# A change to a kernel

A Trainium2 kernel in raw Bass. Each change is traced through the code before it is run; then its result is given, and at the end why.

## The inputs

From the reference program:

~~~python
D_MODEL = 1024
BATCH = 1
SEQ = 1024
DEPTH = 2
PLE_DIM = 256
N_HEADS_DIFF = 4
DIFF_HEAD_DIM = 128
DIFF_HALF = DIFF_HEAD_DIM // 2
N_HEADS_FOX = 4
FOX_HEAD_DIM = 128
DIFF_W = N_HEADS_DIFF * DIFF_HEAD_DIM
FOX_W = N_HEADS_FOX * FOX_HEAD_DIM
MIX_W_EVEN = DIFF_W + FOX_W
EVEN_IN = 3 * DIFF_W + 3 * FOX_W + N_HEADS_FOX
Q_BLOCK = 128
GLA_HEADS = 4
GLA_DK = (D_MODEL // 2) // GLA_HEADS
GLA_DV = D_MODEL // GLA_HEADS
GLA_LOWRANK = 16
GLA_GATE_NORM = 16.0
GLA_CHUNK = 64
MIX_W_ODD = GLA_HEADS * GLA_DV
ODD_IN = 2 * GLA_HEADS * GLA_DK + 2 * GLA_HEADS * GLA_DV + GLA_LOWRANK
D_FF = 4 * D_MODEL
EPS = 1e-6
N_EVEN = (DEPTH + 1) // 2
N_ODD = DEPTH // 2
kernel_name = "hybrid_diff_fox_gla_trunk"
_drawn_inputs = setup_inputs
def setup_inputs(seed: int = 0) -> dict:
    key = jax.random.key(seed)
    ks = jax.random.split(key, 32)
    def nrm(k, shape, scale):
        return jax.random.normal(k, shape, jnp.float32) * scale
    def gain(k, shape):
        return 1.0 + 0.02 * jax.random.normal(k, shape, jnp.float32)
    return {
        "x": nrm(ks[0], (BATCH, SEQ, D_MODEL), 1.0),
        "p": nrm(ks[1], (DEPTH, BATCH, SEQ, PLE_DIM), 1.0),
        "norm_mix": gain(ks[2], (DEPTH, D_MODEL)),
        "norm_mlp": gain(ks[3], (DEPTH, D_MODEL)),
        "norm_ple": gain(ks[4], (DEPTH, D_MODEL)),
        "norm_final": gain(ks[5], (D_MODEL,)),
        "even_w_in": nrm(ks[6], (N_EVEN, D_MODEL, EVEN_IN), D_MODEL ** -0.5),
        "even_b_f": jax.random.uniform(ks[7], (N_EVEN, N_HEADS_FOX), jnp.float32, 1.0, 4.0),
        "lam_q1": nrm(ks[8], (N_EVEN, DIFF_HALF), 0.1),
        "lam_k1": nrm(ks[9], (N_EVEN, DIFF_HALF), 0.1),
        "lam_q2": nrm(ks[10], (N_EVEN, DIFF_HALF), 0.1),
        "lam_k2": nrm(ks[11], (N_EVEN, DIFF_HALF), 0.1),
        "diff_subln": gain(ks[12], (N_EVEN, DIFF_HEAD_DIM)),
        "even_w_o": nrm(ks[13], (N_EVEN, MIX_W_EVEN, D_MODEL), MIX_W_EVEN ** -0.5),
        "odd_w_in": nrm(ks[14], (N_ODD, D_MODEL, ODD_IN), D_MODEL ** -0.5),
        "odd_w_gk": nrm(ks[15], (N_ODD, GLA_LOWRANK, GLA_HEADS * GLA_DK), GLA_LOWRANK ** -0.5),
        "odd_b_gk": nrm(ks[16], (N_ODD, GLA_HEADS * GLA_DK), 0.1),
        "gla_onorm": gain(ks[17], (N_ODD, GLA_DV)),
        "odd_w_o": nrm(ks[18], (N_ODD, MIX_W_ODD, D_MODEL), MIX_W_ODD ** -0.5),
        "w_up": nrm(ks[19], (DEPTH, D_MODEL, D_FF), D_MODEL ** -0.5),
        "w_down": nrm(ks[20], (DEPTH, D_FF, D_MODEL), D_FF ** -0.5),
        "w_ple_gate": nrm(ks[21], (DEPTH, D_MODEL, D_MODEL), D_MODEL ** -0.5),
        "w_ple_proj": nrm(ks[22], (DEPTH, PLE_DIM, D_MODEL), PLE_DIM ** -0.5),
    }
def setup_inputs(seed=0):
    import zlib
    import numpy as np
    out = dict(_drawn_inputs(seed))
    spreads = {}
    factors = {'norm_ple': 49.634,
     'norm_final': 7.282,
     'lam_k1': 8.0,
     'lam_q2': 8.0,
     'diff_subln': 5.114,
     'odd_b_gk': 3.101,
     'gla_onorm': 30.901,
     'norm_mlp': 2.786}
    for name, (base, spread) in spreads.items():
        noise = np.random.default_rng([zlib.crc32(name.encode()), seed]).standard_normal(out[name].shape)
        drawn = base * np.exp(spread * noise) if base else spread * noise
        out[name] = __import__('jax').numpy.asarray(drawn.astype(out[name].dtype))
    for name, factor in factors.items():
        out[name] = (out[name] * factor).astype(out[name].dtype)
    return out
~~~

## The kernel

This version passes the check below. Parts that the changes do not touch are left out, as marked.

~~~python
from contextlib import ExitStack
import concourse.bass as bass
from concourse import mybir
from concourse.alu_op_type import AluOpType as ALU
F32 = mybir.dt.float32
F32R = mybir.dt.float32r
I32 = mybir.dt.int32
ACT = mybir.ActivationFunctionType
AX = mybir.AxisListType.X
ds = bass.ds
P = 128
D = 1024
SEQ = 1024
KT = D // P
# ... lines 15 to 21 stand in the diff
DK = 128
DV = 256
LOWRANK = 16
# ... lines 25 to 30 left out
LOW_ROW = 32
GATE_ROWS = LOW_ROW + DIFF_HEADS
# ... lines 33 to 39 stand in the diff
GROUPS = [1 if i < 4 else 2 for i in range(NQT)]
GROUPS_HEAD = sum(GROUPS)
class Share:
    def __init__(self, counts, units):
        left = KT * units - sum(counts)
        assert left >= 0, left
# ... lines 46 to 59 left out
class Idx:
# ... lines 61 to 66 left out
    def times(self, m):
        return Idx(self.c * m, [(k * m, r) for k, r in self.terms])
# ... lines 69 to 74 left out
    def at(self, add=0):
        v = self.c + add
        for k, r in self.terms:
            v = r * k + v
        return v
    def cols(self, n, scale=None, add=0):
        s = self.times(n if scale is None else scale)
        return ds(s.at(add), n)
class Chain:
    def __init__(self, eng, sem):
        self.eng, self.sem, self.base, self.n = eng, sem, Idx(0), 0
# ... lines 86 to 92 left out
    def leave(self, iterations, steps):
        assert self.n == steps, (self.n, steps)
        base, n = self.saved
# ... lines 96 to 116 stand in the diff
    with ctx:
        def overlay(*groups):
# ... lines 119 to 128 left out
        def sem(name):
            return ctx.enter_context(nc.semaphore(name))
# ... lines 131 to 138 stand in the diff
             ("pt_hi", [P, NQT, 256], F32R), ("pt_lo", [P, NQT, 256], F32R),
             ("v_t", [P, SEQ], F32), ("c_row", [P, SEQ], F32),
             ("q_raw", [P, SEQ], F32), ("k_raw", [P, SEQ], F32)],
            [("o_below", [P, 7, SEQ], F32), ("lmask_built", [P, 8, P], F32)],
            [("o_raw1", [P, KT, SEQ], F32),
             ("dec", [P, SEQ], F32), ("lev", [P, SEQ], F32), ("att", [P, SEQ], F32),
# ... lines 145 to 147 left out
        b_hi, b_lo, o_raw, pt_hi, pt_lo = m["b_hi"], m["b_lo"], m["o_raw"], m["pt_hi"], m["pt_lo"]
# ... lines 149 to 162 left out
        wraw = sb("wraw", [P, 2, KT, P])
        whi = sb("whi", [P, 2, KT, P], F32R)
        wlo = sb("wlo", [P, 2, KT, P], F32R)
        rstd = sb("rstd", [P, SEQ])
        m = overlay([("sumsq", [P, 2, HALF], F32)],
                    [("q2_rest", [P, SEQ], F32R)])
        sumsq, q2_rest = m["sumsq"], m["q2_rest"]
        m = overlay([("zt", [P, 2, HALF], F32), ("zs", [P, 2, HALF], F32)],
                    [("cm", [P, SEQ], F32R), ("q1_rest", [P, SEQ], F32R)])
        zt, zs, cm, q1_rest = m["zt"], m["zs"], m["cm"], m["q1_rest"]
        ones = sb("ones", [P, P])
# ... lines 174 to 179 stand in the diff
        gcol = sb("gcol", [P, 7 * KT])
        colc = sb("colc", [P, 64])
# ... lines 182 to 193 left out
        EPSC = 60
        MARK = 50
# ... lines 196 to 201 stand in the diff
        x_hi_ready, x_lo_ready = sem("x_hi_ready"), sem("x_lo_ready")
        sq_ready, sq_added = sem("sq_ready"), sem("sq_added")
# ... lines 204 to 221 left out
        h_loaded = [sem("h_loaded0"), sem("h_loaded1")]
        h_spilled, p_loaded, out_stored = sem("h_spilled"), sem("p_loaded"), sem("out_stored")
# ... lines 224 to 229 stand in the diff
                                                         sem("lev_sum"), sem("lev_done"))
        ktok_in, ktok_sum, ktok_ready = sem("ktok_in"), sem("ktok_sum"), sem("ktok_ready")
# ... lines 232 to 242 left out
        def state_c(c):
# ... lines 244 to 249 stand in the diff
        def _(sp):
            def load_panel(p):
                if not (isinstance(p.at(), int) and p.at() < 2):
                    sp.wait_ge(w_lo_ready, p.at(-1))
                sp.dma_start(wraw[:, p.parity].rearrange("p k m -> p (k m)"),
                             panels[p.cols(1)].rearrange("a p n -> p (a n)")).then_inc(w_loaded[p.parity], 16)
            def load_panels(first, count):
                if count % 2:
                    load_panel(Idx(first))
                    first, count = first + 1, count - 1
                with sp.Fori(0, count // 2) as i:
                    for s in range(2):
                        load_panel(Idx(first + s, [(2, i)]))
            for layer, st in enumerate(PLAN):
# ... lines 264 to 283 left out
                def residual(o, first):
                    src = x_t if layer == 0 else h_dram
                    for s in range(2):
                        if not (first and layer == 0):
                            sp.wait_ge(h_loaded[s], (o.half() + 4 * layer).times(16).at())
                        sp.dma_start(h[:, (o + s).cols(1)].rearrange("p a n -> p (a n)"),
                                     src[(o + s).cols(1)].rearrange("a p n -> p (a n)")).then_inc(h_loaded[s], 16)
# ... lines 291 to 297 stand in the diff
                        sp.wait_ge(final_ready, (KT - FINAL_GP) * half + o + 2)
                    else:
                        sp.wait_ge(final_gp, FINAL_GP * half + o - (KT - FINAL_GP) + 2)
                    sp.dma_start(out_t[o:o + 2, :, half_cols(half)].rearrange("a p n -> p a n"),
                                 h[:, o:o + 2, half_cols(half)]).then_inc(out_stored, 16)
            sp.wait_ge(out_stored, 16 * KT)
        @block.tensor
        def _(pe):
            def product(out, hi_w, lo_w, hi_x, lo_x, start, stop):
                nc.tensor.matmul(out, hi_w, hi_x, start=start, stop=False, skip_group_check=True)
                nc.tensor.matmul(out, hi_w, lo_x, start=False, stop=False, skip_group_check=True)
                return nc.tensor.matmul(out, lo_w, hi_x, start=False, stop=stop, skip_group_check=True)
# ... lines 310 to 314 left out
            def unit(p, half, hi, lo, x_base=None, k_order=range(KT), places=range(KT), half_major=False):
# ... lines 316 to 321 left out
                for n in places:
# ... lines 323 to 325 left out
                    last = product(gemm_ps[:, half], whi[:, s, k], wlo[:, s, k],
# ... lines 327 to 329 left out
            def panel(p, hi, lo, x_base=None, norm=None, k_order=range(KT), begun=0, half_major=False):
                for half in range(2):
                    unit(p, half, hi, lo, x_base, k_order, range(begun, KT), half_major)
                    if norm is not None and half == 0:
                        norm_sums(norm)
# ... lines 335 to 342 left out
            def stage(p, count, hi, lo, x_base=None, norm=None, k_order=range(KT), begun=0, half_major=False):
                if x_base is not None:
                    for s in range(2):
                        first = s == 0
                        panel(p + s, hi, lo, x_base if first else None, norm if first else None,
                              k_order if first else range(KT), begun if first else 0, half_major)
                    p, count = p + 2, count - 2
                with pe.Fori(0, count // 2) as i:
                    for s in range(2):
                        panel(p + Idx(s, [(2, i)]), hi, lo)
# ... lines 353 to 443 left out
            def gla_head(hd, share, first, v_panel, following):
# ... lines 445 to 478 left out
                for c in range(NQT):
# ... lines 480 to 487 left out
                    for t in range(2):
                        out = s_ps[:, c % 2, t * P:(t + 1) * P]
                        last = nc.tensor.matmul(out, v_tok[:, c, t * P:(t + 1) * P], att[:, cs], start=True,
                                                stop=(c == 0))
                        if c >= 1:
                            last = nc.tensor.matmul(out, state_c(c - 1)[:, t * P:(t + 1) * P], q_dec[:, cs],
# ... lines 494 to 500 left out
                for half in range(2):
                    last = nc.tensor.matmul(s_ps[:, 0, half_cols(half)], ones[:], dec[:, half_cols(half)],
                                            start=True, stop=True)
                last.then_inc(on_sum, 1)
                fill(20)
            def rest_of_layer(layer):
# ... lines 507 to 522 stand in the diff
                    s = p % 2
                    pe.wait_ge(w_lo_ready, p + 1)
                    if j == 0:
                        pe.wait_ge(p_lo_ready, layer + 1)
# ... lines 527 to 529 left out
                    for e in range(2):
# ... lines 531 to 534 left out
                        for b in range(2):
                            for k in range(2):
                                o = k * HALF + (2 * e + b) * P
                                last = product(s_ps[:, 1 - e, half_cols(b)], wh[:, o:o + P], wl[:, o:o + P],
# ... lines 539 to 589 left out
        def _(gp):
# ... lines 591 to 648 left out
            for layer, st in enumerate(PLAN):
                if layer == 1:
                    gp.wait_ge(h_spilled, 16 * KT)
                    gp.wait_ge(x_lo_ready, st["x_mix"] + 16)
                    gp.wait_ge(masks_stored, 16)
                    gp.dma_start(lmask[:].rearrange("p a n -> p (a n)"), m_dram).then_inc(masks_loaded, 16)
                    with gp.Fori(0, GLA_HEADS) as hd:
# ... lines 656 to 661 stand in the diff
                def spill(o):
                    gp.wait_ge(h_ready, o.times(2).at(2))
                    gp.dma_start(h_dram[o.cols(1)].rearrange("a p n -> p (a n)"),
                                 h[:, o.cols(1)].rearrange("p a n -> p (a n)")).then_inc(h_spilled, 16)
                all_squares(st["norm"] + 3, spill if layer == 0 else None)
            for half in range(2):
                gp.wait_ge(norm_root, 2 * 6 + half + 1)
# ... lines 669 to 674 left out
        def _(act):
            steps = Chain(act, a_step)
            A = nc.scalar.activation
            eps = colc[:, EPSC:EPSC + 1]
            def w_hi(p):
                if p.at() is not None and isinstance(p.at(), int) and p.at() >= PANELS:
                    return
                act.wait_ge(w_loaded[p.parity], p.half().times(16).at(16))
                if not (isinstance(p.at(), int) and p.at() < 2):
                    act.wait_ge(unit_ready, p.times(2).at(-2))
                A(whi[:, p.parity], wraw[:, p.parity], ACT.Copy).then_inc(w_hi_ready, 1)
            def finish(n, o, half, next_hi):
                a = o.times(2) + (16 * n + half)
                src = h[:, o.cols(1), half_cols(half)].rearrange("p a n -> p (a n)")
                if not (isinstance(a.at(), int) and a.at() < 2):
                    act.wait_ge(sq_added, a.at(-1))
                A(zs[:, half], src, ACT.Square).then_inc(sq_ready, 1)
                if next_hi is not None:
                    A(next_hi[:, o.cols(1), half_cols(half)].rearrange("p a n -> p (a n)"), src, ACT.Copy,
                      scale=gcol[:, o.cols(1, add=KT * n)]).then_inc(x_hi_ready, 1)
# ... lines 695 to 805 left out
            def gla_head(hd, share, first, following):
# ... lines 807 to 831 left out
                for t, dst in enumerate((dec, lev)):
                    last = A(dst[:], o_raw1[:, (hd.times(2) + t).cols(1)].rearrange("p a n -> p (a n)"), ACT.Square)
# ... lines 834 to 842 left out
            def pairs(count, body):
                with act.Fori(0, count // 2) as i:
                    for s in range(2):
                        body(Idx(s, [(2, i)]))
            def rest_of_layer(layer):
                st = PLAN[layer]
                def wo(o):
                    for half in range(2):
                        act.wait_ge(unit_free, (o + st["wo"]).times(2).at(half + 1))
                        finish(st["norm"] + 1, o, half, b_hi)
# ... lines 853 to 878 stand in the diff
                def sigmoid(p, o, half):
                    act.wait_ge(unit_free, p.times(2).at(half + 1))
                    act.wait_ge(sq_added, (o.times(2) + (16 * (st["norm"] + 3) + half)).at(-1))
                    A(zs[:, half], zt[:, half], ACT.Sigmoid).then_inc(sig_ready, 1)
                def finish_gated(o, half):
                    act.wait_ge(h_ready, o.times(2).at(16 * layer + half + 1))
# ... lines 885 to 964 left out
        def _(dve):
            steps = Chain(dve, v_step)
            V = nc.vector
            def w_lo(p):
                if isinstance(p.at(), int) and p.at() >= PANELS:
                    return
                dve.wait_ge(w_hi_ready, p.at(1))
                V.tensor_tensor(wlo[:, p.parity], wraw[:, p.parity], whi[:, p.parity],
                                ALU.subtract).then_inc(w_lo_ready, 1)
            def tile_of(t, o, half):
                return t[:, o.cols(1), half_cols(half)].rearrange("p a n -> p (a n)")
            def split_lo(n, o, half, x, hi, lo):
                dve.wait_ge(x_hi_ready, x.at(1))
                V.scalar_tensor_tensor(tile_of(lo, o, half), tile_of(h, o, half), gcol[:, o.cols(1, add=KT * n)],
                                       tile_of(hi, o, half), ALU.mult, ALU.subtract).then_inc(x_lo_ready, 1)
            def norm_scale(n):
                dve.wait_ge(norm_root, 2 * n + 2)
            def bank(half, rows=P):
                return gemm_ps[0:rows, half]
# ... lines 984 to 1166 left out
            def gla_head(hd, share, first, following):
# ... lines 1168 to 1248 left out
                for t in range(2):
                    o = o_raw1[:, (hd.times(2) + t).cols(1)].rearrange("p a n -> p (a n)")
                    last = V.tensor_tensor(o, o, dec[:], ALU.mult)
                steps.link(last)
                take(len(share.counts))
            def pairs(count, body, links=0):
                with dve.Fori(0, count // 2) as i:
                    steps.enter(i, links)
                    for s in range(2):
                        body(Idx(s, [(2, i)]))
                    steps.leave(count // 2, links)
            def rest_of_layer(layer):
                st = PLAN[layer]
                def wo(o):
                    for half in range(2):
                        u = (o + st["wo"]).times(2) + half
                        if half == 0:
                            dve.wait_ge(h_loaded[o.parity], (o.half() + 4 * layer).times(16).at(16))
                        dve.wait_ge(unit_ready, u.at(1))
                        V.tensor_tensor(tile_of(h, o, half), bank(half), tile_of(h, o, half),
                                        ALU.add).then_inc(unit_free, 1)
                        split_lo(st["norm"] + 1, o, half, o.times(2) + (st["x_mlp"] + half), b_hi, b_lo)
# ... lines 1271 to 1301 stand in the diff
                norm_scale(n - 1)
                def gate_in(p, half):
                    dve.wait_ge(unit_ready, p.times(2).at(half + 1))
                    V.tensor_tensor(zt[:, half], bank(half), rstd[:, half_cols(half)], ALU.mult).then_inc(unit_free, 1)
# ... lines 1306 to 1435 left out
def kernel(**inputs):
# ... lines 1437 to 1439 left out
    a = {k: np.asarray(v) for k, v in inputs.items()}
    def panel(w):
        k, n = w.shape
        return w.reshape(k // P, P, n // P, P).transpose(2, 1, 0, 3).reshape(n // P, P, -1)
    def padded(w):
# ... lines 1445 to 1455 stand in the diff
    even, odd = a["even_w_in"][0], a["odd_w_in"][0]
    W = DIFF_HEADS * P
    cols = lambda w, c: panel(w[:, c:c + P])
    stream = [panel(padded(twice(even[:, 6 * W:])))]
# ... lines 1460 to 1467 left out
    def gate(hd):
        g = 4 * W + hd * DV
        return [cols(odd, g), cols(odd, g + P)]
    stream += vqk(0) + vqk(1) + gate(0) + vqk(2) + gate(1) + vqk(3) + gate(2) + gate(3)
    stream += layer_tail(a["odd_w_o"][0], 1)
    gains = [g for i in range(2) for g in (a["norm_mix"][i], a["norm_mlp"][i], a["norm_ple"][i])]
    arrays = {
# ... lines 1475 to 1480 stand in the diff
        "g_sub": a["diff_subln"].reshape(P, 1),
        "w_gk": a["odd_w_gk"][0],
        "b_gk": a["odd_b_gk"].reshape(GLA_HEADS, DK).T,
        "g_on": a["gla_onorm"].reshape(2, P).T,
# ... lines 1485 to 1490 left out
    args.append(nc.dram_tensor("out_t", [KT, P, SEQ], F32, kind="ExternalOutput").ap())
# ... lines 1492 to 1495 left out
~~~

## The check

Each version is built for the chip and then run in the instruction-level simulator with its race detector on. The run must end, and the outputs must be finite and agree with the reference within bounds. A version can fail by a data race, a semaphore race, a deadlock, NaN or inf, wrong values, a read of memory that it has not written, or a refusal by the build. The simulator fills memory that was never written with NaN and refuses most reads of bytes that still belong to an earlier tile.

## Change 1, to the kernel above

~~~diff
--- before.py
+++ after.py
@@ -15,7 +15,11 @@
 HALF = SEQ // 2
 NQT = SEQ // P
 FF = 4 * D
-CHUNKS = FF // D
+CHUNKS = FF // HALF
+UPS = HALF // P
+FOLDED = CHUNKS - 1
+PAIRS = KT // 2
+BLOCKS = 7
 HEADS = 8
 DIFF_HEADS = 4
 GLA_HEADS = 4
@@ -33,7 +37,7 @@
 SUB_LAG = DIFF_HEADS
 O_ORDER = [0, 1, 2, 4, 5, 6, 3, 7]
 PANELS_MIX = 1 + 3 * HEADS
-PANELS_MLP = 2 * KT * CHUNKS
+PANELS_MLP = UPS * CHUNKS + PAIRS
 PANELS_LAYER = PANELS_MIX + KT + PANELS_MLP + 4 + KT
 PANELS = 2 * PANELS_LAYER
 FINAL_GP = 2
@@ -96,21 +100,34 @@
         self.base, self.n = base, n + iterations * steps
 def plan_layer(layer):
     p0 = layer * PANELS_LAYER
-    x0 = layer * 128
+    x0 = layer * 64
     s = dict(mix=p0, heads=p0 + 1, wo=p0 + PANELS_MIX)
     s["mlp"] = s["wo"] + KT
+    s["down"] = s["mlp"] + UPS * CHUNKS
     s["gate"] = s["mlp"] + PANELS_MLP
     s["ple"] = s["gate"] + 1
     s["x_mix"] = x0
     s["x_o"] = x0 + 16
     s["x_mlp"] = x0 + 32
-    s["x_hid"] = x0 + 48
-    s["x_ple"] = x0 + 48 + 16 * CHUNKS
+    s["x_ple"] = x0 + 48
     s["norm"] = 3 * layer
-    assert s["x_ple"] + 16 == x0 + 128 and s["heads"] % 2 == s["wo"] % 2
+    assert s["x_ple"] + 16 == x0 + 64 and s["heads"] % 2 == s["wo"] % 2
     return s
 PLAN = [plan_layer(0), plan_layer(1)]
-def build_trunk(nc, x_t, p_t, panels, gains, b_f, lam_vec, g_sub, w_gk, b_gk, g_on, out_t):
+FOLD = [("A11", "B11", "A", True), ("S1", "T1", "D", True), ("A12", "B21", "A", False), ("S2", "T2", "B", True),
+        ("S3", "T3", "E", True), ("S4", "B22", "D", False), ("A22", "T4", "E", True)]
+W_BLOCK = [f[0] for f in FOLD]
+X_BLOCK = [f[1] for f in FOLD]
+A_RAW = {"A11": 0, "A12": 1, "A21": 2, "A22": 3}
+S_RAW = {"S1": 0, "S2": 1, "S3": 2, "S4": 3}
+X_RAW = {"B11": 0, "B21": 2, "B12": 4, "B22": 5, "T1": 3, "T2": 3, "T3": 4, "T4": 6}
+LOAN = {(0, 0): "B11", (0, 1): "B12", (1, 0): "B21", (1, 1): "B22"}
+SUMS_T1, SUMS_V, SUMS_T3, SUMS_T4 = 1, 2, 3, 4
+def folded_chunk(layer, c):
+    return layer * FOLDED + c
+def hid_base(layer, c):
+    return layer * (2 * BLOCKS * FOLDED + 2 * UPS) + 2 * BLOCKS * c
+def build_trunk(nc, x_t, p_t, panels, pairs, gains, b_f, lam_vec, g_sub, w_gk, b_gk, g_on, out_t):
     m_dram = nc.dram_tensor("level_masks", [P, 8 * P], F32, kind="Internal").ap()
     h_dram = nc.dram_tensor("h_spill", [KT, P, SEQ], F32, kind="Internal").ap()
     ctx = ExitStack()
@@ -131,8 +148,12 @@
         m = overlay(
             [("a_hi", [P, KT, SEQ], F32R), ("a_lo", [P, KT, SEQ], F32R)],
             [("p_raw", [P, 2, SEQ], F32), ("p_skip", [P, 6, SEQ], F32), ("pp", [P, KT, SEQ], F32)],
+            [("hid_hi", [P, BLOCKS, 2, HALF], F32R), ("hid_lo", [P, BLOCKS, 2, HALF], F32R),
+             ("w_sums", [P, 4, 2, P], F32), ("u3", [P, HALF], F32)],
+            [("hid_skip", [P, BLOCKS, 2, HALF], F32), ("hid_raw", [P, BLOCKS, 2, HALF], F32)],
         )
         a_hi, a_lo, p_raw, pp = m["a_hi"], m["a_lo"], m["p_raw"], m["pp"]
+        hid_hi, hid_lo, hid_raw, w_sums, u3 = m["hid_hi"], m["hid_lo"], m["hid_raw"], m["w_sums"], m["u3"]
         m = overlay(
             [("b_hi", [P, KT, SEQ], F32R), ("b_lo", [P, KT, SEQ], F32R)],
             [("o_raw", [P, KT, SEQ], F32),
@@ -174,6 +195,7 @@
         ident = sb("ident", [P, P])
         ident_r = sb("ident_r", [P, P], F32R)
         mask_f = zt[:, 0, 0:P]
+        m1, u2 = zs[:, 0], zs[:, 1]
         q_twice, q_rest, k_pair = (q_hi, q_lo), (q1_rest, q2_rest), (k_hi, k_lo)
         mask_r = sb("mask_r", [P, P], F32R)
         negones_r = sb("negones_r", [P, P], F32R)
@@ -196,6 +218,7 @@
         gemm_ps = ctx.enter_context(nc.psum_tensor("gemm_ps", [P, 2, HALF], F32))
         s_ps = ctx.enter_context(nc.psum_tensor("s_ps", [P, 2, SEQ], F32))
         to_ps = ctx.enter_context(nc.psum_tensor("to_ps", [P, SEQ], F32))
+        BANK = {"A": s_ps[:, 0, 0:HALF], "B": s_ps[:, 0, HALF:SEQ], "D": s_ps[:, 1, 0:HALF], "E": s_ps[:, 1, HALF:SEQ]}
         w_loaded = [sem("w_loaded0"), sem("w_loaded1")]
         w_hi_ready, w_lo_ready = sem("w_hi_ready"), sem("w_lo_ready")
         unit_ready, unit_free = sem("unit_ready"), sem("unit_free")
@@ -224,6 +247,13 @@
         p_hi_ready, p_lo_ready = sem("p_hi_ready"), sem("p_lo_ready")
         sig_ready, h_ready, o_gated = sem("sig_ready"), sem("h_ready"), sem("o_gated")
         final_ready, final_gp = sem("final_ready"), sem("final_gp")
+        pair_loaded = [sem("pair_loaded0"), sem("pair_loaded1")]
+        w_sums_ready, blk_hi_ready, blk_lo_ready = sem("w_sums_ready"), sem("blk_hi_ready"), sem("blk_lo_ready")
+        fold_done, m1_ready, fold_read, fold_added = (sem("fold_done"), sem("m1_ready"), sem("fold_read"),
+                                                      sem("fold_added"))
+        raw_ready, x_sums_ready, t2_ready = sem("raw_ready"), sem("x_sums_ready"), sem("t2_ready")
+        hid_hi_ready, hid_lo_ready = sem("hid_hi_ready"), sem("hid_lo_ready")
+        first_ready, first_free = sem("first_ready"), sem("first_free")
         gk_w, gk_sum, gk_in, gk_log = sem("gk_w"), sem("gk_sum"), sem("gk_in"), sem("gk_log")
         vtok_sum, vtok_ready = sem("vtok_sum"), sem("vtok_ready")
         dec_in, dec_exp, lev_ready, lev_sum, lev_done = (sem("dec_in"), sem("dec_exp"), sem("lev_ready"),
@@ -244,6 +274,11 @@
             return state[:, c % 2]
         def map_rows(mp):
             return slice(64 * mp, 64 * mp + 64)
+        def blk(t, layer, j):
+            return t[:, (PLAN[layer]["mlp"] + j // 4) % 2, (j % 4) * 2:(j % 4) * 2 + 2]
+        def raw_blk(layer, q, name):
+            i = A_RAW[name]
+            return wraw[:, (PLAN[layer]["mlp"] + q) % 2, 2 * i:2 * i + 2]
         def half_cols(half):
             return slice(half * HALF, (half + 1) * HALF)
         @block.sync
@@ -291,7 +326,24 @@
                 wo_and_residual(Idx(0), True)
                 with sp.Fori(1, KT // 2) as i:
                     wo_and_residual(Idx(0, [(2, i)]), False)
-                load_panels(st["mlp"], PANELS_MLP + 4 + KT)
+                for c in range(CHUNKS):
+                    for o in range(UPS):
+                        n = st["mlp"] + UPS * c + o
+                        if c and o < 2:
+                            sp.wait_ge(blk_lo_ready, BLOCKS * (PAIRS * folded_chunk(layer, c - 1) + 3 + o))
+                            sp.dma_start(wraw[:, n % 2].rearrange("p k m -> p (k m)"),
+                                         panels[n]).then_inc(w_loaded[n % 2], 16)
+                        else:
+                            load_panel(Idx(n))
+                    for q in range(PAIRS if c < FOLDED else 0):
+                        pair = PAIRS * folded_chunk(layer, c) + q
+                        if q < 2:
+                            sp.wait_ge(w_lo_ready, st["mlp"] + UPS * c + 2 + q + 1)
+                        else:
+                            sp.wait_ge(blk_lo_ready, BLOCKS * (pair - 1))
+                        sp.dma_start(wraw[:, (st["mlp"] + q) % 2].rearrange("p k m -> p (k m)"),
+                                     pairs[pair]).then_inc(pair_loaded[q % 2], 16)
+                load_panels(st["down"], PAIRS + 4 + KT)
             for half in range(2):
                 for o in range(0, KT, 2):
                     if o < KT - FINAL_GP:
@@ -507,16 +559,57 @@
                 st = PLAN[layer]
                 stage(Idx(st["wo"]), KT, a_hi, a_lo, Idx(st["x_o"]), k_order=O_ORDER if layer == 0 else range(KT), begun=KT - 1 if layer == 0 else 0,
                       half_major=layer == 1)
-                def ff_chunk(c, first):
-                    p = c.times(2 * KT) + st["mlp"]
-                    if first:
-                        stage(p, KT, b_hi, b_lo, Idx(st["x_mlp"]), st["norm"] + 1)
-                    else:
-                        stage(p, KT, b_hi, b_lo)
-                    stage(p + KT, KT, a_hi, a_lo, c.times(16) + st["x_hid"])
-                ff_chunk(Idx(0), True)
-                with pe.Fori(1, CHUNKS) as c:
-                    ff_chunk(Idx(0, [(1, c)]), False)
+                def folded_pair(c, q):
+                    pair = PAIRS * folded_chunk(layer, c) + q
+                    read = 6 * (pair - 1)
+                    for j, (_, _, bank, start) in enumerate(FOLD):
+                        pe.wait_ge(blk_lo_ready, BLOCKS * pair + j + 1)
+                        if j == 0 and pair:
+                            pe.wait_ge(fold_read, read + 2)
+                        if j == 1 and pair:
+                            pe.wait_ge(fold_read, read + 5)
+                        if j == 2:
+                            pe.wait_ge(m1_ready, pair + 1)
+                        if j == 4 and pair:
+                            pe.wait_ge(fold_read, read + 6)
+                        if j == 5:
+                            pe.wait_ge(fold_read, read + 6 + 1)
+                        if j == 6:
+                            pe.wait_ge(fold_read, read + 6 + 4)
+                        for kk in range(2):
+                            if q == 0 and (j == 0 or kk == 1):
+                                pe.wait_ge(hid_lo_ready, hid_base(layer, c) + BLOCKS * kk + j + 1)
+                            last = product(BANK[bank], blk(whi, layer, j)[:, kk], blk(wlo, layer, j)[:, kk],
+                                           hid_hi[:, j, kk], hid_lo[:, j, kk], start and kk == 0, kk == 1)
+                        last.then_inc(fold_done, 1)
+                def plain_pair(q):
+                    n, first = st["down"] + q, PAIRS * layer + q
+                    pe.wait_ge(w_lo_ready, n + 1)
+                    for i in range(2):
+                        for half in range(2):
+                            if i == 0 and q:
+                                pe.wait_ge(first_free, 2 * (first - 1) + half + 1)
+                            if i == 1:
+                                pe.wait_ge(unit_free, 2 * n + half - 1)
+                            out = gemm_ps[:, half] if i else to_ps[:, half_cols(half)]
+                            for o in range(UPS):
+                                kk, r = o // 2, o % 2
+                                if q == 0 and i == 0:
+                                    pe.wait_ge(hid_lo_ready, hid_base(layer, FOLDED) + 2 * o + half + 1)
+                                x, k = X_RAW[LOAN[r, half]], 2 * (2 * i + r) + kk
+                                last = product(out, whi[:, n % 2, k], wlo[:, n % 2, k], hid_hi[:, x, kk],
+                                               hid_lo[:, x, kk], o == 0, o == UPS - 1)
+                            last.then_inc(unit_ready if i else first_ready, 1)
+                for c in range(CHUNKS):
+                    for o in range(UPS):
+                        first = c == 0 and o == 0
+                        panel(Idx(st["mlp"] + UPS * c + o), b_hi, b_lo, Idx(st["x_mlp"]) if first else None,
+                              st["norm"] + 1 if first else None)
+                    for q in range(PAIRS):
+                        if c < FOLDED:
+                            folded_pair(c, q)
+                        else:
+                            plain_pair(q)
                 panel(Idx(st["gate"]), b_hi, b_lo, Idx(st["x_ple"]), st["norm"] + 2)
                 for j in range(4):
                     p = st["ple"] + j
@@ -656,6 +749,61 @@
                         gp.wait_ge(on_sq, hd + 1)
                         nc.gpsimd.tensor_tensor(dec[:], dec[:], lev[:], ALU.add).then_inc(on_added, 1)
                 all_squares(st["norm"] + 1)
+                def w_sum(c, q, name):
+                    pair = PAIRS * folded_chunk(layer, c) + q
+                    k = S_RAW[name]
+                    if name == "S1":
+                        gp.wait_ge(pair_loaded[q % 2], 16 * (2 * folded_chunk(layer, c) + q // 2 + 1))
+                    if pair:
+                        gp.wait_ge(blk_lo_ready, BLOCKS * (pair - 1) + W_BLOCK.index(name) + 1)
+                    a11, a12, a21, a22 = (raw_blk(layer, q, n) for n in ("A11", "A12", "A21", "A22"))
+                    if name in ("S2", "S4"):
+                        gp.wait_ge(w_sums_ready, 4 * pair + k)
+                    in0, in1, op = {"S1": (a21, a22, ALU.add), "S2": (w_sums[:, 0], a11, ALU.subtract),
+                                    "S3": (a11, a21, ALU.subtract), "S4": (a12, w_sums[:, 1], ALU.subtract)}[name]
+                    nc.gpsimd.tensor_tensor(w_sums[:, k], in0, in1, op).then_inc(w_sums_ready, 1)
+                def x_sum(c, kk, which):
+                    done = 8 * folded_chunk(layer, c) + 4 * kk
+                    raw = 2 * UPS * (CHUNKS * layer + c) + 4 * kk
+                    b11, b12, b21, b22 = (hid_raw[:, X_RAW[n], kk] for n in ("B11", "B12", "B21", "B22"))
+                    t1, v = hid_raw[:, X_RAW["T1"], kk], hid_raw[:, X_RAW["T4"], kk]
+                    gp.wait_ge(raw_ready, raw + {SUMS_T1: 2, SUMS_V: 3, SUMS_T3: 4, SUMS_T4: 4}[which])
+                    if which in (SUMS_V, SUMS_T4):
+                        gp.wait_ge(x_sums_ready, done + which - 1)
+                    out, in0, in1, op = {SUMS_T1: (t1, b12, b11, ALU.subtract), SUMS_V: (v, b21, t1, ALU.add),
+                                         SUMS_T3: (b12, b22, b12, ALU.subtract),
+                                         SUMS_T4: (v, v, b22, ALU.subtract)}[which]
+                    nc.gpsimd.tensor_tensor(out, in0, in1, op).then_inc(x_sums_ready, 1)
+                def fold_add(c, q, o, half, u, read):
+                    gp.wait_ge(fold_read, 6 * (PAIRS * folded_chunk(layer, c) + q) + read)
+                    out = h[:, 2 * q + o, half_cols(half)]
+                    nc.gpsimd.tensor_tensor(out, out, u, ALU.add).then_inc(fold_added, 1)
+                for c in range(FOLDED):
+                    x_sum(c, 0, SUMS_T1)
+                    x_sum(c, 0, SUMS_V)
+                    x_sum(c, 0, SUMS_T3)
+                    x_sum(c, 0, SUMS_T4)
+                    for name in S_RAW:
+                        w_sum(c, 0, name)
+                    x_sum(c, 1, SUMS_T1)
+                    x_sum(c, 1, SUMS_V)
+                    w_sum(c, 1, "S1")
+                    w_sum(c, 1, "S2")
+                    x_sum(c, 1, SUMS_T3)
+                    x_sum(c, 1, SUMS_T4)
+                    w_sum(c, 1, "S3")
+                    w_sum(c, 1, "S4")
+                    for q in range(PAIRS):
+                        if 1 <= q < PAIRS - 1:
+                            w_sum(c, q + 1, "S1")
+                        if q:
+                            fold_add(c, q - 1, 1, 0, u3[:], 6)
+                        if 1 <= q < PAIRS - 1:
+                            for name in ("S2", "S3", "S4"):
+                                w_sum(c, q + 1, name)
+                        fold_add(c, q, 1, 1, u3[:], 4)
+                        fold_add(c, q, 0, 1, u2, 5)
+                    fold_add(c, PAIRS - 1, 1, 0, u3[:], 6)
                 all_squares(st["norm"] + 2)
                 gp.wait_ge(unit_ready, 2 * st["gate"])
                 gp.dma_start(p_raw[:], p_t[layer].rearrange("k p n -> p k n")).then_inc(p_loaded, 16)
@@ -853,26 +1001,96 @@
                     w_hi(o + (st["wo"] + 2))
                 pairs(KT, wo)
                 norm_root_of(st["norm"] + 1)
-                def ff_chunk(c, last_chunk):
-                    p = c.times(2 * KT) + st["mlp"]
-                    def up(o):
+                def square(c, o, half):
+                    act.wait_ge(unit_free, 2 * (st["mlp"] + UPS * c + o) + half + 1)
+                    name, kk = LOAN[o % 2, half], o // 2
+                    if c == FOLDED or name in ("B11", "B21"):
+                        x = X_RAW[name] if c == FOLDED else X_BLOCK.index(name)
+                        A(hid_hi[:, x, kk], zt[:, half], ACT.Square).then_inc(hid_hi_ready, 1)
+                    A(hid_raw[:, X_RAW[name], kk], zt[:, half], ACT.Square).then_inc(raw_ready, 1)
+                def block_hi(c, kk, name):
+                    done = 8 * folded_chunk(layer, c) + 4 * kk
+                    if name == "T1":
+                        act.wait_ge(x_sums_ready, done + SUMS_T1)
+                    if name == "T2":
+                        act.wait_ge(t2_ready, 2 * folded_chunk(layer, c) + kk + 1)
+                    if name == "T3":
+                        act.wait_ge(x_sums_ready, done + SUMS_T3)
+                    if name == "B22":
+                        act.wait_ge(raw_ready, 2 * UPS * (CHUNKS * layer + c) + 4 * kk + 4)
+                    if name == "T4":
+                        act.wait_ge(x_sums_ready, done + SUMS_T4)
+                    A(hid_hi[:, X_BLOCK.index(name), kk], hid_raw[:, X_RAW[name], kk],
+                      ACT.Copy).then_inc(hid_hi_ready, 1)
+                def w_blk_hi(c, q, j):
+                    pair, name = PAIRS * folded_chunk(layer, c) + q, W_BLOCK[j]
+                    if name == "A11":
+                        act.wait_ge(pair_loaded[q % 2], 16 * (2 * folded_chunk(layer, c) + q // 2 + 1))
+                    if name in S_RAW:
+                        act.wait_ge(w_sums_ready, 4 * pair + S_RAW[name] + 1)
+                    if q:
+                        act.wait_ge(fold_done, BLOCKS * (pair - 1) + j + 1)
+                    else:
+                        act.wait_ge(unit_ready, 2 * (st["mlp"] + UPS * c + 2 + j // 4) + 2)
+                    src = w_sums[:, S_RAW[name]] if name in S_RAW else raw_blk(layer, q, name)
+                    A(blk(whi, layer, j), src, ACT.Copy).then_inc(blk_hi_ready, 1)
+                def copy_m1(c, q):
+                    pair = PAIRS * folded_chunk(layer, c) + q
+                    act.wait_ge(fold_done, BLOCKS * pair + 1)
+                    if pair:
+                        act.wait_ge(fold_read, 6 * (pair - 1) + 3)
+                    A(m1, BANK["A"], ACT.Copy).then_inc(m1_ready, 1)
+                def next_up(c, o):
+                    pair = PAIRS * folded_chunk(layer, c) + PAIRS - 1
+                    act.wait_ge(fold_done, BLOCKS * pair + (4 if o == 0 else BLOCKS))
+                    w_hi(Idx(st["mlp"] + UPS * (c + 1) + o))
+                for c in range(FOLDED):
+                    n = st["mlp"] + UPS * c
+                    square(c, 0, 0)
+                    square(c, 0, 1)
+                    w_hi(Idx(n + 2))
+                    block_hi(c, 0, "T1")
+                    square(c, 1, 0)
+                    square(c, 1, 1)
+                    w_hi(Idx(n + 3))
+                    for name in ("T2", "T3", "B22", "T4"):
+                        block_hi(c, 0, name)
+                    square(c, 2, 0)
+                    square(c, 2, 1)
+                    block_hi(c, 1, "T1")
+                    for j in range(4):
+                        w_blk_hi(c, 0, j)
+                    square(c, 3, 0)
+                    square(c, 3, 1)
+                    copy_m1(c, 0)
+                    block_hi(c, 1, "T2")
+                    block_hi(c, 1, "T3")
+                    block_hi(c, 1, "B22")
+                    w_blk_hi(c, 0, 4)
+                    block_hi(c, 1, "T4")
+                    w_blk_hi(c, 0, 5)
+                    w_blk_hi(c, 0, 6)
+                    for q in range(PAIRS):
+                        if q:
+                            copy_m1(c, q)
+                        for j in range(BLOCKS if q < PAIRS - 1 else 0):
+                            w_blk_hi(c, q + 1, j)
+                    next_up(c, 0)
+                    next_up(c, 1)
+                n = st["mlp"] + UPS * FOLDED
+                for o in range(UPS):
+                    square(FOLDED, o, 0)
+                    square(FOLDED, o, 1)
+                    w_hi(Idx(n + o + 2))
+                for q in range(PAIRS):
+                    for i in range(2):
                         for half in range(2):
-                            act.wait_ge(unit_free, (p + o).times(2).at(half + 1))
-                            A(zs[:, half], zt[:, half], ACT.Square)
-                            A(a_hi[:, o.cols(1), half_cols(half)].rearrange("p a n -> p (a n)"), zt[:, half],
-                              ACT.Square).then_inc(x_hi_ready, 1)
-                        w_hi(p + (o + 2))
-                    def down(o):
-                        if last_chunk:
-                            for half in range(2):
-                                act.wait_ge(unit_free, (p + (o + KT)).times(2).at(half + 1))
-                                finish(st["norm"] + 2, o, half, b_hi)
-                        w_hi(p + (o + KT + 2))
-                    pairs(KT, up)
-                    pairs(KT, down)
-                with act.Fori(0, CHUNKS - 1) as c:
-                    ff_chunk(Idx(0, [(1, c)]), False)
-                ff_chunk(Idx(CHUNKS - 1), True)
+                            if i == 0:
+                                act.wait_ge(first_free, 2 * (PAIRS * layer + q) + half + 1)
+                            else:
+                                act.wait_ge(unit_free, 2 * (st["down"] + q) + half + 1)
+                            finish(st["norm"] + 2, Idx(2 * q + i), half, b_hi)
+                    w_hi(Idx(st["down"] + q + 2))
                 act.wait_ge(p_loaded, 16 * (layer + 1))
                 A(a_hi[:, 4:6], p_raw[:], ACT.Copy).then_inc(p_hi_ready, 1)
                 norm_root_of(st["norm"] + 2)
@@ -1271,31 +1489,135 @@
                     w_lo(o + (st["wo"] + 2))
                 pairs(KT, wo)
                 norm_scale(st["norm"] + 1)
-                def ff_chunk(c, last_chunk):
-                    p = c.times(2 * KT) + st["mlp"]
-                    x = c.times(16) + st["x_hid"]
-                    def up(o):
+                def relu(c, o, half):
+                    n, raw = st["mlp"] + UPS * c + o, 2 * UPS * (CHUNKS * layer + c) + 2 * (o - 1) + half + 1
+                    if raw > 0:
+                        dve.wait_ge(raw_ready, raw)
+                    dve.wait_ge(unit_ready, 2 * n + half + 1)
+                    V.scalar_tensor_tensor(zt[:, half], bank(half), 0.0, rstd[:, half_cols(half)], ALU.max,
+                                           ALU.mult).then_inc(unit_free, 1)
+                def make_t2(c, kk):
+                    f = folded_chunk(layer, c)
+                    dve.wait_ge(raw_ready, 2 * UPS * (CHUNKS * layer + c) + 4 * kk + 4)
+                    dve.wait_ge(x_sums_ready, 8 * f + 4 * kk + SUMS_V)
+                    t = hid_raw[:, X_RAW["T2"], kk]
+                    V.tensor_tensor(t, hid_raw[:, X_RAW["B22"], kk], t, ALU.subtract).then_inc(t2_ready, 1)
+                def block_lo(c, kk, name):
+                    j, sums = X_BLOCK.index(name), 8 * folded_chunk(layer, c) + 4 * kk
+                    if name == "B11":
+                        dve.wait_ge(x_sums_ready, sums + SUMS_T1)
+                    if name == "B21":
+                        dve.wait_ge(x_sums_ready, sums + SUMS_V)
+                    if name == "B22":
+                        dve.wait_ge(x_sums_ready, sums + SUMS_T4)
+                    dve.wait_ge(hid_hi_ready, hid_base(layer, c) + BLOCKS * kk + j + 1)
+                    V.tensor_tensor(hid_lo[:, j, kk], hid_raw[:, X_RAW[name], kk], hid_hi[:, j, kk],
+                                    ALU.subtract).then_inc(hid_lo_ready, 1)
+                def w_blk_lo(c, q, j):
+                    pair, name = PAIRS * folded_chunk(layer, c) + q, W_BLOCK[j]
+                    dve.wait_ge(blk_hi_ready, BLOCKS * pair + j + 1)
+                    src = w_sums[:, S_RAW[name]] if name in S_RAW else raw_blk(layer, q, name)
+                    V.tensor_tensor(blk(wlo, layer, j), src, blk(whi, layer, j),
+                                    ALU.subtract).then_inc(blk_lo_ready, 1)
+                def add_bank(c, q, j, o, half):
+                    pair = PAIRS * folded_chunk(layer, c) + q
+                    dve.wait_ge(fold_done, BLOCKS * pair + j + 1)
+                    out = h[:, 2 * q + o, half_cols(half)]
+                    V.tensor_tensor(out, BANK[FOLD[j][2]], out, ALU.add).then_inc(fold_read, 1)
+                def make_u2(c, q):
+                    pair = PAIRS * folded_chunk(layer, c) + q
+                    dve.wait_ge(fold_done, BLOCKS * pair + 4)
+                    dve.wait_ge(m1_ready, pair + 1)
+                    if pair:
+                        dve.wait_ge(fold_added, 3 * (pair - 1) + 2)
+                    V.tensor_tensor(u2, BANK["B"], m1, ALU.add).then_inc(fold_read, 1)
+                def make_u3(c, q):
+                    pair = PAIRS * folded_chunk(layer, c) + q
+                    dve.wait_ge(fold_done, BLOCKS * pair + 5)
+                    dve.wait_ge(fold_read, 6 * pair + 3)
+                    if pair:
+                        dve.wait_ge(fold_added, 3 * (pair - 1) + 3)
+                    V.tensor_tensor(u3[:], BANK["E"], u2, ALU.add).then_inc(fold_read, 1)
+                for c in range(FOLDED):
+                    n = st["mlp"] + UPS * c
+                    relu(c, 0, 0)
+                    relu(c, 0, 1)
+                    w_lo(Idx(n + 2))
+                    relu(c, 1, 0)
+                    block_lo(c, 0, "B11")
+                    block_lo(c, 0, "T1")
+                    relu(c, 1, 1)
+                    w_lo(Idx(n + 3))
+                    block_lo(c, 0, "B21")
+                    make_t2(c, 0)
+                    block_lo(c, 0, "T2")
+                    block_lo(c, 0, "T3")
+                    relu(c, 2, 0)
+                    block_lo(c, 0, "B22")
+                    block_lo(c, 0, "T4")
+                    relu(c, 2, 1)
+                    for j in range(4):
+                        w_blk_lo(c, 0, j)
+                    relu(c, 3, 0)
+                    block_lo(c, 1, "B11")
+                    block_lo(c, 1, "T1")
+                    block_lo(c, 1, "B21")
+                    relu(c, 3, 1)
+                    make_t2(c, 1)
+                    block_lo(c, 1, "T2")
+                    for q in range(PAIRS):
+                        later = [lambda j=j: w_blk_lo(c, q + 1, j) for j in range(BLOCKS)]
+                        if q == PAIRS - 1:
+                            later = [lambda: None] * 3 + [lambda: w_lo(Idx(n + UPS))] + [lambda: None] * 3
+                        add_bank(c, q, 1, 1, 1)
+                        if q == 0:
+                            block_lo(c, 1, "T3")
+                            w_blk_lo(c, 0, 4)
+                        else:
+                            later[0]()
+                        add_bank(c, q, 2, 0, 0)
+                        if q == 0:
+                            block_lo(c, 1, "B22")
+                            w_blk_lo(c, 0, 5)
+                        else:
+                            later[1]()
+                        make_u2(c, q)
+                        if q == 0:
+                            block_lo(c, 1, "T4")
+                            w_blk_lo(c, 0, 6)
+                            later[0]()
+                            later[1]()
+                        later[2]()
+                        make_u3(c, q)
+                        later[3]()
+                        add_bank(c, q, 5, 0, 1)
+                        later[4]()
+                        add_bank(c, q, 6, 1, 0)
+                        later[5]()
+                        later[6]()
+                    w_lo(Idx(n + UPS + 1))
+                for o in range(UPS):
+                    for half in range(2):
+                        relu(FOLDED, o, half)
+                        x, kk = X_RAW[LOAN[o % 2, half]], o // 2
+                        dve.wait_ge(hid_hi_ready, hid_base(layer, FOLDED) + 2 * o + half + 1)
+                        dve.wait_ge(raw_ready, 2 * UPS * (CHUNKS * layer + FOLDED) + 2 * o + half + 1)
+                        V.tensor_tensor(hid_lo[:, x, kk], hid_raw[:, x, kk], hid_hi[:, x, kk],
+                                        ALU.subtract).then_inc(hid_lo_ready, 1)
+                    w_lo(Idx(st["mlp"] + UPS * FOLDED + o + 2))
+                dve.wait_ge(fold_added, 3 * PAIRS * folded_chunk(layer, FOLDED))
+                for q in range(PAIRS):
+                    for i in range(2):
                         for half in range(2):
-                            dve.wait_ge(unit_ready, (p + o).times(2).at(half + 1))
-                            V.scalar_tensor_tensor(zt[:, half], bank(half), 0.0, rstd[:, half_cols(half)], ALU.max,
-                                                   ALU.mult).then_inc(unit_free, 1)
-                            dve.wait_ge(x_hi_ready, (x + o.times(2)).at(half + 1))
-                            V.tensor_tensor(tile_of(a_lo, o, half), zs[:, half], tile_of(a_hi, o, half),
-                                            ALU.subtract).then_inc(x_lo_ready, 1)
-                        w_lo(p + (o + 2))
-                    def down(o):
-                        for half in range(2):
-                            dve.wait_ge(unit_ready, (p + (o + KT)).times(2).at(half + 1))
-                            V.tensor_tensor(tile_of(h, o, half), bank(half), tile_of(h, o, half),
-                                            ALU.add).then_inc(unit_free, 1)
-                            if last_chunk:
-                                split_lo(st["norm"] + 2, o, half, o.times(2) + (st["x_ple"] + half), b_hi, b_lo)
-                        w_lo(p + (o + KT + 2))
-                    pairs(KT, up)
-                    pairs(KT, down)
-                with dve.Fori(0, CHUNKS - 1) as c:
-                    ff_chunk(Idx(0, [(1, c)]), False)
-                ff_chunk(Idx(CHUNKS - 1), True)
+                            o, out = Idx(2 * q + i), h[:, 2 * q + i, half_cols(half)]
+                            if i == 0:
+                                dve.wait_ge(first_ready, 2 * (PAIRS * layer + q) + half + 1)
+                                V.tensor_tensor(out, to_ps[:, half_cols(half)], out, ALU.add).then_inc(first_free, 1)
+                            else:
+                                dve.wait_ge(unit_ready, 2 * (st["down"] + q) + half + 1)
+                                V.tensor_tensor(out, bank(half), out, ALU.add).then_inc(unit_free, 1)
+                            split_lo(st["norm"] + 2, o, half, Idx(4 * q + 2 * i + half + st["x_ple"]), b_hi, b_lo)
+                    w_lo(Idx(st["down"] + q + 2))
                 n = st["norm"] + 3
                 dve.wait_ge(p_hi_ready, layer + 1)
                 V.tensor_tensor(a_hi[:, 6:8], p_raw[:], a_hi[:, 4:6], ALU.subtract).then_inc(p_lo_ready, 1)
@@ -1445,11 +1767,12 @@
         return np.concatenate([w, np.zeros((w.shape[0], P - w.shape[1]), w.dtype)], axis=1)
     def twice(w):
         return np.concatenate([w, np.zeros((w.shape[0], LOW_ROW - w.shape[1]), w.dtype), w], axis=1)
+    def down_pairs(w):
+        t = w.reshape(-1, 2, 2, P, PAIRS, 2, P).transpose(0, 4, 3, 5, 2, 1, 6)
+        return t.reshape(-1, P, D)
     def layer_tail(w_o, i):
         up, down = a["w_up"][i], a["w_down"][i]
-        parts = [panel(w_o)]
-        for c in range(CHUNKS):
-            parts += [panel(up[:, c * D:(c + 1) * D]), panel(down[c * D:(c + 1) * D])]
+        parts = [panel(w_o), panel(up), down_pairs(down[FOLDED * HALF:])]
         proj = a["w_ple_proj"][i].reshape(2, P, 2, HALF).transpose(2, 1, 0, 3).reshape(2, P, -1)
         gate = panel(a["w_ple_gate"][i])
         return parts + [gate[:1], proj, proj, gate[1:]]
@@ -1475,6 +1798,7 @@
         "x_t": a["x"][0].T.reshape(KT, P, SEQ),
         "p_t": a["p"][:, 0].transpose(0, 2, 1).reshape(2, 2, P, SEQ),
         "panels": np.concatenate(stream),
+        "pairs": np.concatenate([down_pairs(a["w_down"][i][:FOLDED * HALF]) for i in range(2)]),
         "gains": np.stack(gains + [a["norm_final"]]).reshape(7 * KT, P).T,
         "b_f": twice(a["even_b_f"].reshape(1, DIFF_HEADS)).T,
         "lam_vec": np.concatenate([a["lam_q1"], a["lam_k1"], a["lam_q2"], a["lam_k2"]]),
~~~

### Trace

1. Hunks in order.
   - Constants: CHUNKS=8, UPS=4, FOLDED=7, PAIRS=4, BLOCKS=7; PANELS_MLP=4*8+4=36, PANELS_LAYER=81.
   - Plan: x stride 64, new "down"; FOLD tables and index helpers.
   - SBUF overlay: hid_hi, hid_lo, w_sums, u3, and hid_raw behind hid_skip; m1 and u2 are views of zs.
   - PSUM: BANK names four banks of s_ps; to_ps is used for the plain pairs.
   - Semaphores: pair_loaded, blk_*, fold_*, raw/x_sums/t2, hid_*, first_*.
   - SP loads panels and pairs; PE, Pool, ACT and DVE get the folded MLP; the host packs `down_pairs`.

2. Plan. Layer 0: wo=25, mlp=33, down=65, gate=69. Layer 1: heads=82, wo=106. Parities agree, and 48+16=64 meets the assert. The host emits 8+32+4+1+2+2+7 = 56 tail panels; with 25 mix panels that is 81, so the stream agrees.

3. Space. hid_hi 28672, hid_lo 28672, w_sums 4096 and u3 2048 make 63488 bytes, below the 65536 of a_hi plus a_lo. hid_skip plus hid_raw end at 57344. Nothing grows, but hid_raw lies exactly on hid_lo, so aliasing must be followed.

4. Algebra. S1=A21+A22, S2=S1-A11, S3=A11-A21, S4=A12-S2; T1=B12-B11, T2=B22-T1, T3=B22-B12, T4=B21+T1-B22. Row 0 half 0 gets M1+A12*B21 from bank A. Half 1 gets bank D (S1T1+S4B22) plus u2 (M1+S2T2). Row 1 half 1 gets S1T1 plus u3; half 0 gets A22*T4 plus u3, and T4 has the sign that makes addition right. All four quadrants are Winograd's.

5. Packing. Chunk rows split as (kk, r, P), and the transpose gives block index 4i+2r+kk. `A_RAW` times 2 plus kk and plain `k = 2 * (2 * i + r) + kk` match, as does LOAN with r=o%2, kk=o//2.

6. Does a lo write destroy a raw value still wanted? B11 lo (slot 0) waits for SUMS_T1. T1 lo goes to slot 1, which no raw uses. B21 lo (slot 2) waits for SUMS_V. make_t2 overwrites slot 3 after SUMS_V, and behind T1's lo on DVE, which waited for T1's hi. T3 overwrites B12 after T1 on Pool. B22 lo waits for SUMS_T4, and its `hid_hi_ready` wait covers T2's hi, which ACT gives only after make_t2's t2_ready. T4 uses V in slot 6 and waits `done + which - 1` = done+3. Each alias has its wait.

7. Counts of hid_hi_ready: ACT emits B11, T1, B21, T2, T3, B22, T4 for kk=0, then the same for kk=1 around copy_m1. This equals BLOCKS*kk+j+1. Plain chunk: eight increments, base 98 in layer 0, and the next layer's base is 106. raw_ready gains 8 per chunk: 64 per layer. relu(c,0,half) waits 8c-1+half, the previous square of that zt half.

8. PE, pair 0: j0 needs blk_lo 1 and hid_lo 8; j2 needs m1_ready 1; j5 needs fold_read 1 (bank D read); j6 needs fold_read 4 (bank E read into u3). Pair 1: j0 needs fold_read 2, j1 5, j4 6. Bank B at j3 has no wait of its own; j1's 5 covers make_u2's 3. Banks are whole 2 KiB, so `start` clears only its own, and the start=False groups keep their bits, as the Trainium skill's PSUM page describes.

9. Are earlier s_ps and to_ps readers clear at a layer's first use? They can only be ACT or DVE. The first blk_lo and hid_lo increments come behind these on both engines. No PE write overtakes them.

10. DVE fold_read order: add1, add2, u2, u3, add5, add6. Pool fold_added order: (1,1), (0,1), (1,0). make_u2 waits 3(pair-1)+2 and make_u3 3(pair-1)+3: the right last readers of u2 and u3. m1 is rewritten after fold_read 6(pair-1)+3. For h between chunks, make_u3 of q=3 covers q=0 to 2, and the next chunk reaches q=3 after more such waits. The plain part waits 84 in layer 0, all 28 pairs. make_u3 also waits for its own engine's u2 through fold_read 6*pair+3, so the DRAIN warning for DVE is met.

11. Weight buffers. Pairs q=0,1 load after w_lo_ready of panel n+2+q; q=2,3 after blk_lo 7*(pair-1). Next panel n+4 waits 7*(4f+3), so pair 2 is consumed; n+5 waits for pair 3. Pool's raw reads precede the S blocks' lo. No two loads in flight share a semaphore. whi reuse: q=0 waits for the unit of panel n+2+j//4; later pairs for fold_done of the same j; next_up for 4, then 7, matching blocks 0-3 and 4-6.

12. Does w_sums get overwritten early? S1 of pair 1 waits blk_lo 2, S2 4, S3 5, S4 6. S2 and S4 also wait for w_sums_ready 4*pair+1 and +3, so the Pool read of an earlier Pool result is ordered.

13. Deadlock walk, c=0. DVE stops at T1's lo before relu(1,1); ACT gives T1's hi after w_hi(n+2), needing only panel n. B22's lo before relu(2,1) needs w_hi(n+3), hence panel n+1, which relu(0,1) frees. ACT's w_blk_hi 0-3 need panel n+2, which needs relu(1,1). B21 kk=1 needs square(3,0), after relu(3,0). T2's kk=1 hi is behind copy_m1, needing only j0: hid_lo 8 and blk_lo 1, both already issued by DVE.

14. Middle: q=1. Pool's w_sum(2,S1) waits for pair 2's load (pair 0 consumed) and blk_lo of pair 1, finished in DVE's q=0 trip. Then fold_add(0,1,0) releases make_u3. q=3: later[3] is w_lo(n+4), whose w_hi needs fold_done 4 and a load already permitted. Last, w_lo(n+5) needs fold_done 7, already passed by add_bank 6. No cycle is seen.

15. Chunk turnover: ACT's first square of c+1 follows next_up(c,1), which waits for fold_done 7 of the last pair, so PE has left hid_hi and hid_lo. Pool and DVE writes follow the new raw_ready.

16. Plain pairs: unit_ready rises twice per pair, keeping 2*n; to_ps has first_ready/first_free. `finish` writes zs after first_free, behind DVE's fold_added wait, so m1 and u2 are dead. p_raw's DMA waits unit_ready 2*gate, when PE has ended with hid_hi. Pool touches no PSUM.

17. First use in a layer: ACT writes hid_hi after unit_free of the first up panel, behind wo's matmuls on PE; w_sums and u3 come later still. norm_sums and unit internals are left out.

18. Weighing: every suspicion closed on printed lines. The riskiest new access is the in-place hid_lo over hid_raw, closed by the x_sums waits in block_lo and make_t2 together with block_lo's `hid_hi_ready` wait. Remaining risk is rounding growth from the folded sums, small in fp32 with hi/lo splits, and hidden code. The forecast is a pass.

Verdict before the run: it passes the check (chance of passing: 85 in 100).

### Result

The version passed the check.

## Why change 1 passed

A near version failed with a data race:

~~~text
RaceCondition: Single-core race (core 0)
READ(wlo) without proper synchronization with prior op WRITE(wlo) which is DVE instruction #625, but this READ is only synchronized with DVE instructions through #620.
Prior Instruction I-20004 : DVE TensorTensor wait:S[blk_hi_ready]>=5 out=[dt.float32r@wlo_set:[[2048, 128], [1, 256]]] in=[dt.float32@w_sums_set+512:[[1024, 128], [1, 256]], dt.float32r@whi_set:[[2048, 128], [1, 256]]] op=AluOpType.subtract  update:S[blk_lo_ready]++1
[cut]
~~~

From that version to this one:

~~~diff
--- before.py
+++ after.py
@@ -116,5 +116,5 @@
 PLAN = [plan_layer(0), plan_layer(1)]
 FOLD = [("A11", "B11", "A", True), ("S1", "T1", "D", True), ("A12", "B21", "A", False), ("S2", "T2", "B", True),
-        ("S3", "T3", "E", True), ("S4", "B22", "D", False), ("A22", "T4", "E", False)]
+        ("S3", "T3", "E", True), ("S4", "B22", "D", False), ("A22", "T4", "E", True)]
 W_BLOCK = [f[0] for f in FOLD]
 X_BLOCK = [f[1] for f in FOLD]
@@ -1571,18 +1571,22 @@
                             later = [lambda: None] * 3 + [lambda: w_lo(Idx(n + UPS))] + [lambda: None] * 3
                         add_bank(c, q, 1, 1, 1)
-                        later[0]()
                         if q == 0:
                             block_lo(c, 1, "T3")
+                            w_blk_lo(c, 0, 4)
+                        else:
+                            later[0]()
                         add_bank(c, q, 2, 0, 0)
-                        later[1]()
                         if q == 0:
                             block_lo(c, 1, "B22")
-                            w_blk_lo(c, 0, 4)
+                            w_blk_lo(c, 0, 5)
+                        else:
+                            later[1]()
                         make_u2(c, q)
-                        later[2]()
                         if q == 0:
                             block_lo(c, 1, "T4")
-                            w_blk_lo(c, 0, 5)
                             w_blk_lo(c, 0, 6)
+                            later[0]()
+                            later[1]()
+                        later[2]()
                         make_u3(c, q)
                         later[3]()
~~~

The rule comes from the code: `blk_lo_ready` is one counter, and PE reads it as a position. `pe.wait_ge(blk_lo_ready, BLOCKS * pair + j + 1)` is right only if DVE finishes blocks in the order pair 0 j=0..6, then pair 1 j=0. The tight place is the q == 0 trip, where DVE handles the tail of pair 0 and the head of pair 1 together.

Here `w_blk_lo(c, 0, 4)`, `5` and `6` come first, and `later[0]()` and `later[1]()` follow, so the fifth increment is block 4.

In the near version `later[0]()` ran before them, so the fifth increment belonged to pair 1, block 0. DVE then issued T3's lo, `add_bank`, `later[1]()`, B22's lo and `w_blk_lo(c, 0, 4)`. Counting on from #620 gives #625, the instruction named, with `blk_hi_ready`>=5 and input `w_sums_set+512`, which is S3. PE's wait for 5 was met at #620, before block 4's `wlo` was written. The message cuts off the reading instruction; it is likely PE's j=4 product.

The diff also turns the last `FOLD` start flag to True. With False, block 6 would add onto the S3*T3 still in bank E, which `u3` already holds, so row 1 half 0 would count it twice. That is a separate fault of values, and this message does not report it.

The simulator pass does not prove the chip's behaviour.

The trace in hindsight. The forecast was right. Steps 6, 8, 10 and 12 closed the aliasing, bank, fold-addition and `w_sums` risks with correct numbers, among them 84 fold additions in layer 0 and S waits of 2, 4, 5 and 6.

The place the near version broke was not closed. Steps 8 and 11 used `blk_lo_ready` thresholds, and step 14 placed pair 1's blocks in "DVE's q=0 trip", but no step listed DVE's increments there to show that blocks 4, 5 and 6 of pair 0 precede block 0 of pair 1. Step 7 did that listing for `hid_hi_ready`, and step 10 for `fold_read` and `fold_added`, but none did it for `blk_lo_ready`. Steps 9 and 17 leaned on left-out lines. The result settles the doubts over rounding and hidden code for this check.

To carry over. Where one semaphore counts blocks by position and the producer interleaves the tail of one group with the head of the next, list its increments in program order and match each against the consumer's threshold.
